# A change to a kernel

A Trainium2 kernel in raw Bass. Each change is traced through the code before it is run; then its result is given, and at the end why.

## The inputs

From the reference program:

~~~python
D_MODEL = 1024
BATCH = 1
SEQ = 1024
DEPTH = 1
GRID_W = 64
CTX_LEN = 256
RET_HEADS = 4
RET_DV = D_MODEL // (2 * RET_HEADS)
RET_DK = RET_DV // 2
HG_HEADS = 4
HG_DV = D_MODEL // (2 * HG_HEADS)
HG_DK = HG_DV
RET_QK_W = RET_HEADS * RET_DK
RET_V_W = RET_HEADS * RET_DV
HG_K_W = HG_HEADS * HG_DK
HG_V_W = HG_HEADS * HG_DV
PROJ_WIDTHS = (RET_QK_W, RET_QK_W, RET_V_W, RET_V_W, HG_K_W, HG_K_W, HG_K_W, HG_V_W, HG_V_W)
PROJ_W = sum(PROJ_WIDTHS)
CHUNK = 64
ROPE_BASE = 10000.0
EPS = 1e-6
N_EXPERTS = 32
TOP_K = 4
D_FF = D_MODEL
SWIGLU_LIMIT = 7.0
SWIGLU_ALPHA = 1.702
MOE_BLOCK = 128
kernel_name = "hybrid_retention_hgrn2_moe_dit"
_drawn_inputs = setup_inputs
def setup_inputs(seed: int = 0) -> dict:
    key = jax.random.key(seed)
    ks = jax.random.split(key, 20)
    f32 = jnp.float32
    sd = D_MODEL ** -0.5
    nrm = lambda k, s: jax.random.normal(k, s, f32)
    return {
        "x": nrm(ks[0], (BATCH, SEQ, D_MODEL)),
        "c": nrm(ks[1], (BATCH, D_MODEL)),
        "ctx": nrm(ks[2], (BATCH, CTX_LEN, D_MODEL)),
        "c_ctx": nrm(ks[3], (D_MODEL,)),
        "w_ada": nrm(ks[4], (DEPTH, D_MODEL, 6 * D_MODEL)) * sd,
        "b_ada": nrm(ks[5], (DEPTH, 6 * D_MODEL)) * 0.02,
        "norm_mix_w": 1.0 + 0.02 * nrm(ks[6], (DEPTH, D_MODEL)),
        "norm_ffn_w": 1.0 + 0.02 * nrm(ks[7], (DEPTH, D_MODEL)),
        "w_in": nrm(ks[8], (DEPTH, D_MODEL, PROJ_W)) * sd,
        "w_out": nrm(ks[9], (DEPTH, D_MODEL, D_MODEL)) * sd,
        "hg_lb": nrm(ks[10], (DEPTH + 1, 2, HG_K_W)) * 0.5,
        "hg_norm_w": 1.0 + 0.02 * nrm(ks[11], (DEPTH, HG_DV)),
        "router_w": nrm(ks[12], (DEPTH, D_MODEL, N_EXPERTS)) * sd,
        "router_b": nrm(ks[13], (DEPTH, N_EXPERTS)) * 0.01,
        "w1": nrm(ks[14], (DEPTH, N_EXPERTS, D_MODEL, 2 * D_FF)) * sd,
        "b1": nrm(ks[15], (DEPTH, N_EXPERTS, 2 * D_FF)) * 0.02,
        "w2": nrm(ks[16], (DEPTH, N_EXPERTS, D_FF, D_MODEL)) * (D_FF ** -0.5),
        "b2": nrm(ks[17], (DEPTH, N_EXPERTS, D_MODEL)) * 0.02,
        "norm_final_w": 1.0 + 0.02 * nrm(ks[18], (D_MODEL,)),
    }
def setup_inputs(seed=0):
    import zlib
    import numpy as np
    out = dict(_drawn_inputs(seed))
    spreads = {}
    factors = {'hg_lb': 2.714,
     'hg_norm_w': 2.982,
     'router_b': 2.855,
     'b1': 6.587,
     'b2': 8.0,
     'norm_final_w': 2.874}
    for name, (base, spread) in spreads.items():
        noise = np.random.default_rng([zlib.crc32(name.encode()), seed]).standard_normal(out[name].shape)
        drawn = base * np.exp(spread * noise) if base else spread * noise
        out[name] = jnp.asarray(drawn.astype(out[name].dtype))
    for name, factor in factors.items():
        out[name] = (out[name] * factor).astype(out[name].dtype)
    return out
~~~

## The kernel

This version passes the check below. Parts that the changes do not touch are left out, as marked.

~~~python
from contextlib import ExitStack
import numpy as np
import concourse.bass as bass
from concourse import mybir
F32 = mybir.dt.float32
F32R = mybir.dt.float32r
U32 = mybir.dt.uint32
I32 = mybir.dt.int32
ALU = mybir.AluOpType
ACT = mybir.ActivationFunctionType
AX = mybir.AxisListType
P = 128
D = 1024
KT = D // P
CTX, SEQ = 256, 1024
CT, LT = CTX // P, SEQ // P
NT = CT + LT
N = CTX + SEQ
HEADS = 4
# ... lines 20 to 22 left out
NE = 32
TOPK = 4
EPS = 1e-6
CAP = 256
LIMIT = 7.0
PARTS = SEQ // CAP
UNITS = NE + TOPK * SEQ // CAP
SLOTS = 4
WSLOT = 2048
PIECES, RING = 12, 4
# ... lines 33 to 38 stand in the diff
    f = np.float32
    out = {"ident": np.eye(P, dtype=f)}
    t = np.arange(SEQ)
    inv = 10000.0 ** (-np.arange(RDK // 4) / (RDK // 4))
    ang = np.concatenate([(t // 64)[:, None] * inv, (t % 64)[:, None] * inv], 1)
    out["cos"] = np.cos(ang).astype(f).reshape(LT, P, HALF).transpose(1, 0, 2).reshape(P, LT * HALF)
    out["sin"] = np.sin(ang).astype(f).reshape(LT, P, HALF).transpose(1, 0, 2).reshape(P, LT * HALF)
    h = np.arange(HEADS)
# ... lines 47 to 58 left out
    out["scanmask"] = np.tile((np.arange(N) % P != 0).astype(f)[None], (P, 1))
# ... lines 60 to 71 left out
    def __init__(self, engine, sem, base=0):
        self.engine, self.sem, self.base, self.n = engine, sem, base, 0
# ... lines 74 to 82 left out
class Machine:
    def __init__(self, nc, ctx):
        self.nc, self.ctx, self.sem_ctx, self.sems = nc, ctx, ctx, []
    def sb(self, name, shape, dt=F32):
        return self.ctx.enter_context(self.nc.sbuf_tensor(name, shape, dt))
    def sb_twice(self, name, shape):
        at = -(-self.nc.sbuf_base // 32) * 32
# ... lines 90 to 93 left out
    def sem(self, name):
        self.sems.append(self.sem_ctx.enter_context(self.nc.semaphore(name)))
        return self.sems[-1]
# ... lines 97 to 105 left out
def modulate(nc, m, dram, keep):
    with ExitStack() as ctx:
# ... lines 108 to 129 left out
        squared = t.sem("squared")
        ms_ready = t.sem("ms_ready")
        root_ready = t.sem("root_ready")
# ... lines 133 to 145 left out
        slots, landed, released = keep["slots"], keep["landed"], keep["released"]
        uT, lb, oml = keep["uT"], keep["lb"], keep["oml"]
# ... lines 148 to 152 left out
        def _(sp):
# ... lines 154 to 176 left out
        def _(act):
# ... lines 178 to 198 left out
        def _(v):
# ... lines 200 to 232 left out
            v.wait_ge(evacuated, 2 * NT)
            for k in range(KT):
                for b, (a, z) in enumerate([(CTX, N), (0, CTX)]):
                    v.tensor_scalar(uT[:, k, a:z], uT[:, k, a:z], acol[:, k, b:b + 1], bcol[:, k, b:b + 1], ALU.mult, ALU.add).then_inc(keep["u_ready"], 1)
        @block.tensor
        def _(pe):
# ... lines 239 to 243 left out
            def columns(k):
                n = 3 * k
                pe.wait_ge(landed[n % SLOTS], 16 * (n // SLOTS + 1))
                for j in range(16):
                    mm = pe.matmul(pa[:, 2 * j:2 * j + 2], slots[n % SLOTS][:, j * P:(j + 1) * P], sc[:, :, k],
                                   start=(k == 0 and j == 0), stop=(k == KT - 1), skip_group_check=True)
                mm.then_inc(released[n % SLOTS], 1)
# ... lines 251 to 259 left out
            for k in range(KT):
                columns(k)
                if 1 <= k <= NT // 2:
# ... lines 263 to 266 left out
            for j in range(8):
                n = PLAN.index((2 if j >= 4 else 1, KT - 1))
                pe.wait_ge(released[n % SLOTS], n // SLOTS + 1)
# ... lines 270 to 272 left out
def project(pe, out, uT, tile, w, cols):
    for k in range(KT):
        mm = pe.matmul(out, uT[:, k, tile * P:(tile + 1) * P], w[:, k, cols], start=(k == 0), stop=(k == KT - 1))
    return mm
def hgrn2(nc, m, dram, keep):
    with ExitStack() as ctx:
        t = Machine(nc, ctx).stage(keep)
        HT = LT // 2
        HN = HT * P
        NL = len(LEVELS)
# ... lines 283 to 290 stand in the diff
        wq = t.sb("h_wq", [P, NL, HN])
        val = [t.sb(f"h_val{i}", [P, NT, P]) for i in range(2)]
        gate = t.sb("h_gate", [P, LT, P])
        o = t.sb("h_o", [P, LT, P])
        ktok = [t.sb(f"h_ktok{d}", [P, NT, P]) for d in range(2)]
        cumb = ktok[0][:].rearrange("p i n -> p (i n)")
        state = [t.sb(f"h_state{d}", [P, LT + 1, P]) for d in range(2)]
        total = t.sb("h_total", [P, 2, NT])
# ... lines 299 to 302 left out
        bound = t.sb("h_bound", [P, HEADS, 2, 3])
        masks = t.sb("h_masks", [P, NM, P])
        picked = t.sb("h_picked", [P, NM, P])
        nw = t.sb("h_nw", [P, P])
        qdec = [slots[2][:, d * SEQ:(d + 1) * SEQ] for d in range(2)]
        q = [slots[3][:, i * SEQ:(i + 1) * SEQ] for i in range(2)]
        W = [slots[i // 2][:, (i % 2) * D:(i % 2 + 1) * D].rearrange("p (k n) -> p k n", k=KT) for i in range(RINGS)]
        pj = [t.ps(f"h_pj{i}") for i in range(2)]
        ps = [t.ps(f"h_ps{i}") for i in range(4)]
        po = t.ps("h_po")
# ... lines 313 to 323 stand in the diff
            sem, count = (("z_done", 6 * h + 3), ("z_done", 6 * h + 6), ("q_done", 2 * h + 2), ("v_done", 3 * h + 3), ("g_done", 2 * h + 2))[i]
            e.wait_ge(S[sem], count)
        def group_read(e, n):
            h, i = divmod(n, GROUPS)
            if i < 6:
                e.wait_ge(S["z_copied"], 6 * h + i + 1)
            elif i < 8:
                e.wait_ge(S["q_ready"], 2 * h + i - 5)
            elif i < 11:
                e.wait_ge(S["v_ready"], 3 * h + i - 7)
            else:
                e.wait_ge(S["gate_part"], 2 * h + i - 10)
        def bank(h, i):
            return pj[(GROUPS * h + i) % 2]
# ... lines 338 to 340 left out
        def _(sp):
            def store(h):
                sp.wait_ge(S["o_ready"], LT * (h + 1))
                sp.dma_start(dram["merged"].rearrange("(i p) n -> p i n", p=P)[:, :, (HEADS + h) * P:(HEADS + h + 1) * P], o[:]).then_inc(S["o_out"], 16)
            for n in range(CHUNKS * HEADS):
                h, i = divmod(n, CHUNKS)
                if i == 1 and h >= 2:
                    store(h - 2)
                if n >= RINGS:
                    chunk_used(sp, n - RINGS)
                at = h * P + (O_ZF, O_ZB, O_HQ, O_HV, O_HG)[i]
                sp.dma_start(W[n % RINGS], win[:, :, at:at + P]).then_inc(w_in[n % RINGS], 16)
                if n == RINGS - 1:
# ... lines 354 to 359 stand in the diff
        @block.tensor
        def _(pe):
            def begin(h, i, chunk):
                n = GROUPS * h + i
                if n >= 2:
                    group_read(pe, n - 2)
                c = CHUNKS * h + chunk
                pe.wait_ge(w_in[c % RINGS], 16 * (c // RINGS + 1))
                return W[c % RINGS]
            def gates_of_keys(h, d, j):
                a, z = RNG[j]
                w = begin(h, 3 * d + j, d)
                for k in range(KT):
                    mm = pe.matmul(bank(h, 3 * d + j)[:, 0:z - a], w[:, k, :], uT[:, k, a:z], start=(k == 0), stop=(k == KT - 1))
                mm.then_inc(S["z_done"], 1)
            def queries(h, j):
                w = begin(h, 6 + j, 2)
                for k in range(KT):
                    mm = pe.matmul(bank(h, 6 + j)[:], w[:, k, :], uT[:, k, CTX + j * 512:CTX + (j + 1) * 512], start=(k == 0), stop=(k == KT - 1))
                mm.then_inc(S["q_done"], 1)
            def values(h, g):
                w = begin(h, 8 + g, 3)
                for i in range(min(4, NT - 4 * g)):
                    mm = project(pe, bank(h, 8 + g)[:, i * P:(i + 1) * P], uT, 4 * g + i, w, slice(0, P))
                mm.then_inc(S["v_done"], 1)
            def output_gates(h, g):
                w = begin(h, 11 + g, 4)
# ... lines 387 to 392 stand in the diff
                if n == 1:
                    pe.wait_ge(S["o_ready"], LT * h)
                pe.wait_ge(S["ktok_ready"], 6 * h + max(0, n - 1))
                for i in range(min(4, NT - 4 * g)):
# ... lines 397 to 399 left out
            def updates(h):
                pe.wait_ge(S["picked"], 2 * LT * h)
                pe.wait_ge(S["v_ready"], 3 * h + 3)
                for n in range(6):
                    d, g = divmod(n, 3)
# ... lines 405 to 407 left out
                    for i in range(min(4, NT - 4 * g)):
                        c = 4 * g + i
                        mm = pe.matmul(ps[n % 4][:, i * P:(i + 1) * P], ktok[d][:, c, :], val[h % 2][:, c, :], start=True, stop=True)
                    mm.then_inc(S["u_done"], 1)
            def scores(h, j):
                half, i = divmod(j, HT)
                two = ps[2 * (j % 2)], ps[2 * (j % 2) + 1]
                if j >= 2:
                    pe.wait_ge(S["picked"], 2 * (LT * h + j - 1))
                if j == 0:
                    pe.wait_ge(S["states"], 2 * (LT + 1) * (h + 1))
                if i == 0:
                    pe.wait_ge(S["lev_ready"], 2 * h + half + 1)
                c = slice(i * P, (i + 1) * P)
                pe.matmul(two[0][:, 0:P], wk[:, NL, c], q[h % 2][:, j * P:(j + 1) * P], start=True, stop=True)
                for l, hl in enumerate(LEVELS[:2]):
# ... lines 424 to 427 left out
                for r in range(1, NM):
                    mm = pe.matmul(two[r // 4][:, (r % 4) * P:(r % 4 + 1) * P], wk[:, r + 1, c], wq[:, r + 1, c], start=True, stop=True)
                mm.then_inc(S["s_done"], 1)
            def output(h, j):
                if j == 0:
                    pe.wait_ge(S["dec_ready"], 4 * h + 4)
                pe.wait_ge(S["st_ready"], LT * h + j + 1)
                if j == HT:
                    pe.wait_ge(S["o_ready"], LT * h + HT)
                out = po[:, (j % HT) * P:(j % HT + 1) * P]
                pe.matmul(out, st[j % 2][:], val[h % 2][:, CT + j, :], start=True, stop=False)
                for d in range(2):
                    mm = pe.matmul(out, qdec[d][:, j * P:(j + 1) * P], state[d][:, j, :], start=False, stop=(d == 1))
                mm.then_inc(S["o_done"], 1)
            pe.wait_ge(keep["u_ready"], 2 * KT)
            for h in range(-1, HEADS):
                now, more = h >= 0, h + 1 < HEADS
                if now:
                    for j in range(HT):
                        scores(h, j)
                        if j:
# ... lines 449 to 456 stand in the diff
                    for j in range(3):
                        gates_of_keys(h + 1, 1, j)
                if now:
                    for j in range(HT, LT):
                        scores(h, j)
                        if j > HT:
# ... lines 463 to 468 stand in the diff
                    queries(h + 1, 1)
                    for g in range(3):
                        values(h + 1, g)
                        turn_keys(h + 1, 2 * g)
# ... lines 473 to 477 left out
        def _(act):
            def copy_z(h, n):
                d, j = divmod(n, 3)
                a, z = RNG[j]
                act.wait_ge(S["z_done"], 6 * h + n + 1)
                if h >= 2 and n == 0:
                    act.wait_ge(S["lev_ready"], 2 * (h - 1))
                act.activation(key[h % 2][d][:, a:z], bank(h, n)[:, 0:z - a], ACT.Copy).then_inc(S["z_copied"], 1)
            def logs(h):
                for d in range(2):
                    act.wait_ge(S["z_copied"], 6 * h + 3 * d + 3)
                    act.activation(key[h % 2][d][:], key[h % 2][d][:], ACT.Sigmoid).then_inc(S["z_sig"], 1)
                for d in range(2):
                    act.wait_ge(S["z_sig"], 2 * h + d + 1)
                    if h >= 2:
                        act.wait_ge(S["lev_sub"], 8 * NL * (h - 1))
                    act.activation(cum[h % 2][d][:], key[h % 2][d][:], ACT.Ln, scale=bound[:, h, d, 1:2], bias=bound[:, h, d, 0:1]).then_inc(S["logf"], 1)
            def decays(h):
                c = cum[h % 2]
# ... lines 497 to 502 left out
                act.wait_ge(S["o_done"], LT * h)
# ... lines 504 to 513 left out
            def value(h, g):
                act.wait_ge(S["v_done"], 3 * h + g + 1)
                if h >= 2:
                    act.wait_ge(S["o_done"], LT * (h - 1))
                n = min(4, NT - 4 * g)
                act.activation(val[h % 2][:, 4 * g:4 * g + n, :], bank(h, 8 + g)[:, 0:n * P].rearrange("p (i n) -> p i n", i=n), ACT.Copy).then_inc(S["v_ready"], 1)
            def turned_keys(h, n):
                d, g = divmod(n, 3)
                m_ = min(4, NT - 4 * g)
                act.wait_ge(S["turned"], 6 * h + n + 1)
                act.wait_ge(S["u_done"], 6 * h)
                act.wait_ge(S["exped"], 6 * h + 6)
                act.activation(ktok[d][:, 4 * g:4 * g + m_, :], tb[n % 2][:, 0:m_ * P].rearrange("p (i n) -> p i n", i=m_), ACT.Copy).then_inc(S["ktok_ready"], 1)
            def gate_sig(h, g):
# ... lines 528 to 533 stand in the diff
                    for x in (wk, wq):
                        act.activation(x[:, l, :], x[:, l, :], ACT.Exp).then_inc(S["lev_exp"], 1)
            def roots(h, half):
                act.wait_ge(S["o_done"], LT * h + (half + 1) * HT)
                act.wait_ge(S["o_ready"], LT * h)
                for j in range(half * HT, half * HT + HT):
                    if h or j:
                        act.wait_ge(S["squared"], LT * h + j)
                    act.activation(sq[:], po[:, (j % HT) * P:(j % HT + 1) * P], ACT.Square, accum_out=ms[:, j:j + 1]).then_inc(S["squared"], 1)
                act.wait_ge(S["squared"], LT * h + (half + 1) * HT)
                act.activation(ms[:, half * HT:(half + 1) * HT], ms[:, half * HT:(half + 1) * HT], ACT.Sqrt, scale=1.0 / P, bias=eps[:]).then_inc(S["root_ready"], 1)
            act.wait_ge(S["eps_set"], 1)
            act.wait_ge(S["bounds"], 3)
            for h in range(-1, HEADS):
                now, more = h >= 0, h + 1 < HEADS
                if more:
                    copy_z(h + 1, 0)
                if now:
                    roots(h, 0)
# ... lines 553 to 564 stand in the diff
                    logs(h + 1)
                if now:
                    roots(h, 1)
                if more:
                    decays(h + 1)
# ... lines 570 to 579 left out
        def _(g):
            c3 = lambda x, a=0, z=N: x[:, a:z].rearrange("p (i n) -> p i n", n=P)
            def decays(h):
                c = cum[h % 2]
                g.wait_ge(S["cumulated"], 2 * h + 1)
                g.wait_ge(S["turned"], 6 * h)
                g.tensor_tensor(c3(kdec[0]), c3(c[0])[:, :, P - 1:P].to_broadcast((P, NT, P)), c3(c[0]), ALU.subtract).then_inc(S["pool_sub"], 1)
# ... lines 587 to 589 left out
                g.wait_ge(S["o_done"], LT * h)
                g.tensor_tensor(c3(qdec[1], 0, SEQ), c3(cumb, CTX)[:, :, P - 1:P].to_broadcast((P, LT, P)), c3(c[1], CTX), ALU.subtract).then_inc(S["pool_sub"], 1)
            def levels(h, half):
                c = cum[h % 2]
                g.wait_ge(S["s_done"], LT * h + half * HT)
                for l, hl in enumerate(LEVELS):
                    nb = HN // (2 * hl)
                    fwd, bwd = (view(c[d][:, CTX + half * HN:CTX + (half + 1) * HN], hl) for d in range(2))
# ... lines 598 to 600 left out
                    for out, x, y in ((k4[:, :, 0], mf, fwd[:, :, 0]), (k4[:, :, 1], bwd[:, :, 1], mb),
                                      (q4[:, :, 0], mb, bwd[:, :, 0]), (q4[:, :, 1], fwd[:, :, 1], mf)):
                        g.tensor_tensor(out, x, y, ALU.subtract).then_inc(S["lev_sub"], 1)
# ... lines 604 to 611 left out
        def _(v):
            c = Steps(v, S["dve"])
            def cumulate(h, d):
                v.wait_ge(S["logf"], 2 * h + d + 1)
                if d == 0:
                    v.tensor_tensor_scan(cum[h % 2][0][:], scan[:], cum[h % 2][0][:], 0.0, ALU.mult, ALU.add).then_inc(S["cumulated"], 1)
# ... lines 618 to 624 left out
            def queries(h):
                for j in range(2):
                    v.wait_ge(S["q_sig"], 2 * h + j + 1)
                    at = slice(j * 512, (j + 1) * 512)
                    v.tensor_tensor(q[h % 2][:, at], bank(h, 6 + j)[:], q[h % 2][:, at], ALU.mult).then_inc(S["q_ready"], 1)
            def decayed(h, n):
                to, by = ((kdec[0][:], key[h % 2][0][:]), (kdec[1][:], key[h % 2][1][:]), (qdec[0], q[h % 2]), (qdec[1], q[h % 2]))[n]
# ... lines 632 to 643 left out
            def levels(h, half):
                lo = half * HN
                k0, k1 = (key[h % 2][d][:, CTX + lo:CTX + lo + HN] for d in range(2))
                at = 4 * NL * h + half * 2 * NL
# ... lines 648 to 655 left out
                    v.tensor_tensor(wq[:, l, :], wq[:, l, :], q[h % 2][:, lo:lo + HN], ALU.mult).then_inc(S["lev_ready" if l == NL - 1 else "lev_mul"], 1)
            def states(h):
# ... lines 658 to 660 left out
                for d in range(2):
                    v.wait_ge(S["u_done"], 6 * h + 3 * d + 3)
                    U = lambda i: ps[(3 * d + i // 4) % 4][:, (i % 4) * P:(i % 4 + 1) * P]
                    x, a = state[d], total[:, d, :]
                    s.link(v.tensor_copy(x[:, LT, :], U(d)))
                    first, order = (0, range(LT - 1)) if d == 0 else (LT - 1, range(LT - 1, 0, -1))
                    s.link(v.scalar_tensor_tensor(x[:, first, :], x[:, LT, :], a[:, 1 - d:2 - d], U(1 - d), ALU.mult, ALU.add))
                    for j in order:
                        to = j + 1 if d == 0 else j - 1
                        s.link(v.scalar_tensor_tensor(x[:, to, :], x[:, j, :], a[:, CT + j:CT + j + 1], U(CT + j), ALU.mult, ALU.add))
                assert s.n == 2 * (LT + 1)
            def pick(h, j):
                n = LT * h + j
                v.wait_ge(S["s_done"], n + 1)
                if n:
                    v.wait_ge(S["st_ready"], n)
                v.tensor_tensor(picked[:, 0:4, :], ps[2 * (j % 2)][:].rearrange("p (r n) -> p r n", r=4), masks[:, 0:4, :], ALU.mult).then_inc(S["picked"], 1)
                v.tensor_tensor(picked[:, 4:NM, :], ps[2 * (j % 2) + 1][:, 0:(NM - 4) * P].rearrange("p (r n) -> p r n", n=P), masks[:, 4:NM, :], ALU.mult).then_inc(S["picked"], 1)
                v.wait_ge(S["picked"], 2 * n + 2)
                if n >= 2:
                    v.wait_ge(S["o_done"], n - 1)
                v.tensor_reduce(st[j % 2][:], picked[:].rearrange("p r n -> p n r"), AX.X, ALU.add).then_inc(S["st_ready"], 1)
            def finish(h, half):
                sl = slice(half * HT, half * HT + HT)
                v.wait_ge(S["root_ready"], 2 * h + half + 1)
                c.link(v.reciprocal(ms[:, sl], ms[:, sl]))
                v.wait_ge(S["gate_ready"], 2 * h + 2)
                v.wait_ge(S["o_out"], 16 * h)
                for j in range(half * HT, half * HT + HT):
                    v.scalar_tensor_tensor(o[:, j, :], po[:, (j % HT) * P:(j % HT + 1) * P], ms[:, j:j + 1], gate[:, j, :], ALU.mult, ALU.mult).then_inc(S["o_ready"], 1)
            v.memset(eps[:], EPS).then_inc(S["eps_set"], 1)
            v.wait_ge(keep["lb_ready"], 2)
            for n, (src, sign) in enumerate([(keep["lb"], 1.0), (keep["oml"], 1.0), (keep["oml"], -1.0)]):
# ... lines 694 to 696 left out
            for h in range(-1, HEADS):
                now, more = h >= 0, h + 1 < HEADS
# ... lines 699 to 705 left out
                if more:
# ... lines 707 to 709 left out
                if more:
# ... lines 711 to 713 left out
                if more:
# ... lines 715 to 717 left out
                if more:
                    decayed(h + 1, 0)
                    decayed(h + 1, 1)
                    queries(h + 1)
                    decayed(h + 1, 2)
                    decayed(h + 1, 3)
                    levels(h + 1, 0)
# ... lines 725 to 730 stand in the diff
        KH = KT // 2
        uT, ulo, slots, slots_r = keep["uT"], keep["uT_r"], keep["slots"], keep["slots_r"]
        uhi = t.sb("p_uhi", [P, KT, N], F32R)
        whi = [t.sb(f"p_whi{i}", [P, WSLOT], F32R) for i in range(SLOTS)]
# ... lines 735 to 766 stand in the diff
                        if i == first and k % KH == 0:
                            pe.wait_ge(S["w_low"], 2 * n + k // KH + 1)
                        tok, w = slice(i * P, (i + 1) * P), slice(k % KH * 512, (k % KH + 1) * 512)
                        pe.matmul(out[:], uhi[:, k, tok], whi[s][:, w], start=(k == 0), stop=False)
                        pe.matmul(out[:], uhi[:, k, tok], slots_r[s][:, w], start=False, stop=False)
                        mm = pe.matmul(out[:], ulo[:, k, tok], whi[s][:, w], start=False, stop=(k == KT - 1))
                    mm.then_inc(S["done"], 1)
        @block.scalar
        def _(act):
            def high(n, half):
                i = (2 * n + half) % SLOTS
                act.wait_ge(w_in[i], 16 * ((2 * n + half) // SLOTS + 1))
                act.activation(whi[i][:], slots[i][:], ACT.Copy).then_inc(S["w_high"], 1)
            def high_rows(i):
                tok = slice(i * P, (i + 1) * P)
                act.activation(uhi[:, :, tok], uT[:, :, tok], ACT.Copy).then_inc(S["u_high"], 1)
# ... lines 783 to 793 stand in the diff
                    act.activation(to[:, i - first, :], pb[x % 4][:], ACT.Copy).then_inc(S["taken"], 1)
            act.wait_ge(S["taken"], BASE[-1])
        @block.vector
        def _(v):
            def low(n, half):
                i = (2 * n + half) % SLOTS
                v.wait_ge(S["w_high"], 2 * n + half + 1)
                v.tensor_tensor(slots_r[i][:], slots[i][:], whi[i][:].bitcast(F32), ALU.subtract).then_inc(S["w_low"], 1)
            def low_rows(i):
                tok = slice(i * P, (i + 1) * P)
                v.wait_ge(S["u_high"], i + 1)
                v.tensor_tensor(ulo[:, :, tok], uT[:, :, tok], uhi[:, :, tok].bitcast(F32), ALU.subtract).then_inc(S["u_low"], 1)
# ... lines 806 to 808 left out
            for i in range(1, NT):
# ... lines 810 to 813 left out
def retention(nc, m, dram, keep):
    with ExitStack() as ctx:
        t = Machine(nc, ctx).stage(keep)
        rv, rqk, rg = keep["rv"], keep["rqk"], keep["rg"]
# ... lines 818 to 820 left out
        kd = [t.sb(f"r_kd{i}", [P, NT, P]) for i in range(2)]
# ... lines 822 to 840 left out
        S = {x: t.sem("r_" + x) for x in names}
# ... lines 842 to 846 left out
        def _(sp):
# ... lines 848 to 855 left out
        def _(pe):
# ... lines 857 to 871 left out
            def updates(h):
# ... lines 873 to 875 left out
                for g in range(3):
                    for i in range(4 if g < 2 else 2):
                        mm = pe.matmul(pu[g][:, i * P:(i + 1) * P], kd[h % 2][:, 4 * g + i, :], rv[:, 4 * g + i, h * P:(h + 1) * P], start=True, stop=True)
                    mm.then_inc(S["u_done"], 1)
            def scores(h, g):
# ... lines 881 to 884 left out
                for i in range(4):
                    mm = pe.matmul(ps[:, i * P:(i + 1) * P], kT[h % 2][:, 4 * g + i, :], qT[h % 2][:, 4 * g + i, :], start=True, stop=True)
                mm.then_inc(S["s_done"], 1)
            def outputs(h):
                pe.wait_ge(S["states_ready"], h + 1)
                for g in range(2):
# ... lines 891 to 894 left out
                    for i in range(4):
                        j = 4 * g + i
                        pe.matmul(po[g][:, i * P:(i + 1) * P], qdT[h % 2][:, j, :], state[h % 2][:, j, :], start=True, stop=False)
                        mm = pe.matmul(po[g][:, i * P:(i + 1) * P], st[:, j, :], rv[:, CT + j, h * P:(h + 1) * P], start=False, stop=True)
# ... lines 899 to 915 left out
        def _(g):
            t.clear_stale(g)
        @block.gpsimd
        def _(g):
            t.clear_stale(g)
        @block.scalar
        def _(act):
# ... lines 923 to 982 left out
        def _(v):
# ... lines 984 to 1004 left out
            def states(h):
# ... lines 1006 to 1009 left out
                U = lambda b, i: pu[i // 4][b * RDK:(b + 1) * RDK, (i % 4) * P:(i % 4 + 1) * P]
# ... lines 1011 to 1026 left out
                v.tensor_tensor(st[:, 4 * g:4 * g + 4, :], ps[:].rearrange("p (i n) -> p i n", i=4), decay[:, h].unsqueeze(1).to_broadcast((P, 4, P)), ALU.mult).then_inc(S["st_ready"], 1)
# ... lines 1028 to 1032 left out
                    v.scalar_tensor_tensor(o[:, h, j, :], po[j // 4][:, (j % 4) * P:(j % 4 + 1) * P], ms[h % 2][:, j:j + 1], sig[h % 2][:, j, :], ALU.mult, ALU.mult).then_inc(S["o_ready"], 1)
# ... lines 1034 to 1047 left out
def route(nc, m, dram, keep):
    with ExitStack() as ctx:
# ... lines 1050 to 1086 left out
        more = t.sb("o_more", [NE, 3, PARTS])
# ... lines 1088 to 1091 left out
        py = [t.ps(f"o_py{j}", [P, 2, 512]) for j in range(2)]
# ... lines 1093 to 1097 left out
        S = {n: t.sem("o_" + n) for n in names}
# ... lines 1099 to 1143 left out
        def _(pe):
# ... lines 1145 to 1154 left out
            def project_out(i):
                if i >= 2:
                    pe.wait_ge(S["h_ready"], i - 1)
                for k in range(KT):
# ... lines 1159 to 1162 left out
                    for n in range(2):
# ... lines 1164 to 1167 left out
                        mm = pe.matmul(out, mlo[i % 2][:, k, :], whi[k // 2][:, w], start=False, stop=(k == KT - 1))
                mm.then_inc(S["y_done"], 1)
            def logits(i):
# ... lines 1171 to 1177 left out
                for k in range(KT):
                    if k % 4 == 0:
                        pe.wait_ge(S["vT_ready"], 2 * i + k // 4 + 1)
                    mm = pe.matmul(pl[:, 0:NE], vT[:, k, :], rw[:, k, :], start=(k == 0), stop=(k == KT - 1))
# ... lines 1182 to 1211 left out
        def _(act):
            def high_rows(i):
                for n in range(2):
                    act.wait_ge(S["m_turned"], 2 * i + n + 1)
                    act.activation(mhi[i % 2][:, 4 * n:4 * n + 4, :], tb[n][:].rearrange("p (k n) -> p k n", k=4), ACT.Copy).then_inc(S["mhi_ready"], 1)
# ... lines 1217 to 1259 left out
        def _(v):
            c = Steps(v, S["dve"])
            def low_rows(i):
                for n in range(2):
                    v.wait_ge(S["mhi_ready"], 2 * i + n + 1)
                    at = (slice(None), slice(4 * n, 4 * n + 4), slice(None))
# ... lines 1266 to 1354 left out
            c.link(v.memset(more[0:1, 0, 0:1], 1.0))
            v.tensor_reduce(n_parts[:], more[:, 0, :], AX.X, ALU.add).then_inc(S["unit_step"], 1)
# ... lines 1357 to 1359 left out
            c.link(v.tensor_tensor(more[:, 2, :], cnt[:, 1:2].to_broadcast((NE, PARTS)), iota[:, 0:PARTS], ALU.add))
            for j in range(PARTS):
                c.did(v.tensor_scalar(mine[:, j, :], iota[:, 0:UNITS], more[:, 2, j:j + 1], more[:, 0, j:j + 1], ALU.is_equal, ALU.mult))
# ... lines 1363 to 1366 left out
            c.did(v.tensor_scalar(units[:, 1, :], mine[:, 0, :], more[:, 1, 0:1], None, ALU.mult))
            c.link(v.tensor_scalar(units[:, 3, :], mine[:, 0, :], begin_all[:, 0:1], None, ALU.mult))
            for j in range(1, PARTS):
                c.did(v.scalar_tensor_tensor(units[:, 1, :], mine[:, j, :], more[:, 1, j:j + 1], units[:, 1, :], ALU.mult, ALU.add))
                c.link(v.scalar_tensor_tensor(units[:, 3, :], mine[:, j, :], begin_all[:, j:j + 1], units[:, 3, :], ALU.mult, ALU.add))
            v.sem_inc(S["unit_step"], 1)
            for at in range(NE, P, NE):
                c.did(v.tensor_copy(keep["own"][at:at + NE], keep["own"][0:NE]))
# ... lines 1375 to 1382 left out
        def _(g):
# ... lines 1384 to 1387 left out
                    g.wait_ge(S["dest_ready"], n // TOPK + 1)
                    g.wait_ge(S["pairs_ready"], n // TOPK + 1)
                g.indirect_dma_start(dram["lists"], bass.IndirectOffsetOnAxis(ap=desti[:, n:n + 1], axis=0),
                                     pairs[:, n // TOPK, n % TOPK, :], None).then_inc(S["scattered"], 16)
# ... lines 1392 to 1399 stand in the diff
    at = SBUF_TOP
    def top(name, shape, dt=F32):
        nonlocal at
        at -= 4 * int(np.prod(shape[1:]))
        return nc.alloc_sbuf_tensor_at(name, shape, dt, offset=at)
# ... lines 1405 to 1408 left out
    keep["top"] = at
def load_piece(sp, dram, keep, raw, i, e):
    w = (dram["w1"] if i < 8 else dram["w2"])[0][e, :, :].rearrange("a (k p) n -> p (a k) n", p=P)
    if i < 8:
        col = (i // 2 % 2) * D + (i // 4) * 512
        w = w[:, i % 2 * (KT // 2):(i % 2 + 1) * (KT // 2), col:col + 512]
        to = raw[:].rearrange("p (k n) -> p k n", k=KT // 2)
    else:
        w = w[:, 2 * (i - 8):2 * (i - 8) + 2, :]
        to = raw[:].rearrange("p (k n) -> p k n", k=2)
    sp.dma_start(to, w).then_inc(keep["w_in"][i], 16)
def experts(nc, m, dram, keep):
    with ExitStack() as ctx:
        t = Machine(nc, ctx).stage(keep)
        NB = CAP // P
        KH = KT // 2
        more = [t.sb_twice(f"e_slot{i}", [P, WSLOT]) for i in range(SLOTS, PIECES)]
        raw = keep["slots"] + [x[0] for x in more]
        wlo = keep["slots_r"] + [x[1] for x in more]
        whi, yo, bias = keep["whi"], keep["yo"], keep["bias"]
        pick1, pick2 = keep["pick"]
        w_in = keep["w_in"]
# ... lines 1431 to 1446 left out
        S = {n: t.sem("e_" + n) for n in names}
# ... lines 1448 to 1450 left out
        FIRST, GROUPS = 2, 8
# ... lines 1452 to 1460 left out
        def groups_of(nb):
            step = 2 if nb == 1 else 1
            first = 0 if nb == 1 else NB
# ... lines 1464 to 1467 left out
        def _(sp):
# ... lines 1469 to 1488 left out
        def _(g):
            def load_lists(u):
                at = g.value_load(U[0:1, bass.ds(u + 3 * UNITS, 1)], min_val=0, max_val=NE * SEQ - CAP)
# ... lines 1492 to 1537 left out
        def _(pe):
# ... lines 1539 to 1546 left out
            with pe.Fori(0, n_units) as u:
                cnt = count_of(pe, u)
                base = u * GROUPS + FIRST
                def body(nb):
# ... lines 1551 to 1566 left out
                    def products(i, b):
# ... lines 1568 to 1573 left out
                        for k in range(KH):
                            w = slice(k * 512, (k + 1) * 512)
                            kk = i % 2 * KH + k
                            mm = three(out[:, b, :], xhi, xlo, kk, slice(b * P, (b + 1) * P), whi[i % RING][:, w], wlo[i][:, w], kk == KT - 1)
                        return mm
                    def up(i):
                        for b in range(nb):
                            mm = products(i, b)
# ... lines 1582 to 1592 left out
                    def down(i, between=None):
                        pe.wait_ge(S["wlo_made"], u * PIECES + (i + 1))
                        for j in range(2):
                            out = acc[Y_ACC[j]]
                            for b in range(nb):
                                if i == 8:
                                    pe.matmul(out[:, b, :], pick2[:], bias[:, j * 512:(j + 1) * 512], start=True, stop=False)
                                for k in range(2):
                                    w = slice(k * D + j * 512, k * D + (j + 1) * 512)
                                    kk = 2 * (i - 8) + k
                                    mm = three(out[:, b, :], ahi, alo, kk, slice(b * P, (b + 1) * P), whi[i % RING][:, w], wlo[i][:, w], kk == KT - 1)
# ... lines 1604 to 1636 left out
        def _(act):
# ... lines 1638 to 1686 left out
        def _(v):
# ... lines 1688 to 1696 left out
            def low_part(to, hi, k4, b, g, count, step):
                v.wait_ge(S["hi_made"], count)
                at = (slice(None), slice(4 * k4, 4 * k4 + 4), slice(b * P, (b + 1) * P))
# ... lines 1700 to 1779 left out
def finish(nc, m, dram, keep):
    with ExitStack() as ctx:
# ... lines 1782 to 1786 left out
        w_in, squared, ms_ready, root_ready, inv_ready, ready, out = (t.sem("f_" + n) for n in ("w_in", "squared", "ms_ready", "root_ready", "inv_ready", "ready", "out"))
# ... lines 1788 to 1790 left out
        def _(sp):
            for i in range(LT):
                sp.dma_start(x[:, i, :], dram["sum"][i * P:(i + 1) * P, :]).then_inc(x_in[i], 16)
            sp.dma_start(nw[:], dram["norm_final_w"].rearrange("(a n) -> a n", a=1).to_broadcast((P, D))).then_inc(w_in, 16)
# ... lines 1795 to 1799 left out
        def _(act):
            for i in range(LT):
                act.wait_ge(x_in[i], 16)
                if i:
                    act.wait_ge(squared, i)
                act.activation(sq[:], x[:, i, :], ACT.Square, accum_out=ms[:, i:i + 1]).then_inc(squared, 1)
            for i in range(LT):
                act.wait_ge(ms_ready, i + 1)
                act.activation(ms[:, i:i + 1], ms[:, i:i + 1], ACT.Sqrt).then_inc(root_ready, 1)
        @block.vector
        def _(v):
            v.wait_ge(w_in, 16)
            for i in range(LT):
                r = ms[:, i:i + 1]
                v.wait_ge(squared, i + 1)
                v.tensor_scalar(r, r, 1.0 / D, EPS, ALU.mult, ALU.add).then_inc(ms_ready, 1)
            for i in range(LT):
                r = ms[:, i:i + 1]
                v.wait_ge(root_ready, i + 1)
# ... lines 1819 to 1821 left out
IN = ["x", "c", "ctx", "c_ctx", "w_ada", "b_ada", "norm_mix_w", "norm_ffn_w", "w_in", "w_out", "hg_lb",
      "hg_norm_w", "router_w", "router_b", "w1", "b1", "w2", "b2", "norm_final_w"]
def build(nc, dram, stages=99):
    with ExitStack() as ctx:
        m = Machine(nc, ctx)
        dram["ada_rows"] = nc.dram_tensor("ada_rows", [1, 4 * D], F32, kind="Internal").ap()
        dram["v_rows"] = nc.dram_tensor("v_rows", [SEQ, D], F32, kind="Internal").ap()
        dram["sum"] = nc.dram_tensor("sum", [SEQ + CAP, D], F32, kind="Internal").ap()
        dram["lists"] = nc.dram_tensor("lists", [NE * SEQ, 2], F32, kind="Internal").ap()
        dram["merged"] = nc.dram_tensor("merged", [SEQ, D], F32, kind="Internal").ap()
# ... lines 1832 to 1838 stand in the diff
        )
# ... lines 1840 to 1848 stand in the diff
        keep["own"] = m.sb("own", [P, UNITS])
        with ExitStack() as mix:
            t = Machine(nc, mix)
            keep["ret_o"] = t.sb("ret_o", [P, HEADS, LT, P])
            keep["hg_o"] = t.sb("hg_o", [P, LT, HEADS * P])
# ... lines 1854 to 1865 left out
    arrays, dram = {}, {}
# ... lines 1867 to 1875 left out
~~~

## The check

Each version is built for the chip and then run in the instruction-level simulator with its race detector on. The run must end, and the outputs must be finite and agree with the reference within bounds. A version can fail by a data race, a semaphore race, a deadlock, NaN or inf, wrong values, a read of memory that it has not written, or a refusal by the build. The simulator fills memory that was never written with NaN and refuses most reads of bytes that still belong to an earlier tile.

## Change 1, to the kernel above

~~~diff
--- before.py
+++ after.py
@@ -33,6 +33,7 @@
 SBUF_TOP = 229344
 LEVELS = [64, 32, 16, 8, 4, 2, 1]
 FINE = LEVELS[2:]
+EARLY = 4
 O_RQ, O_RK, O_RV, O_RG, O_HQ, O_ZF, O_ZB, O_HV, O_HG = 0, 256, 512, 1024, 1536, 2048, 2560, 3072, 3584
 def constants():
     p = np.arange(P)
@@ -283,8 +284,9 @@
         NM = len(FINE) + 1
         CHUNKS, RINGS, GROUPS = 5, 4, 13
         slots, uT, ident = keep["slots"], keep["uT"], keep["ident"]
-        key = [[t.sb(f"h_key{i}{d}", [P, N]) for d in range(2)] for i in range(2)]
-        cum = [[t.sb(f"h_cum{i}{d}", [P, N]) for d in range(2)] for i in range(2)]
+        over = lambda name, n: nc.alloc_sbuf_tensor_at(name, [P, N], F32, offset=keep["rqk_at"] + 4 * N * n)
+        key = [[over(f"h_key0{d}", d) for d in range(2)], [t.sb(f"h_key1{d}", [P, N]) for d in range(2)]]
+        cum = [[over(f"h_cum0{d}", 2 + d) for d in range(2)], [t.sb(f"h_cum1{d}", [P, N]) for d in range(2)]]
         scan = t.sb("h_scan", [P, N])
         kdec = [t.sb(f"h_kdec{d}", [P, N]) for d in range(2)]
         wk = t.sb("h_wk", [P, NL + 1, HN])
@@ -313,11 +315,12 @@
         tb = [t.ps("h_tb"), po]
         names = """const_in dve eps_set bounds z_done z_copied z_sig logf q_done q_sig q_ready v_done v_ready g_done g_sig gate_part gate_ready
         cumulated keys_ready pool_sub exped dec_ready turned ktok_ready u_done states lev_sum lev_sub lev_exp lev_mul lev_ready s_done
-        picked st_ready o_done squared root_ready o_ready o_out""".split()
+        picked st_ready o_done squared root_ready o_ready o_out rows_done rows_taken""".split()
         S = {x: t.sem("h_" + x) for x in names}
         w_in = [t.sem(f"h_w_in{i}") for i in range(RINGS)]
         win = dram["w_in"][0].rearrange("(k p) n -> p k n", p=P)
         RNG = [(0, CTX), (CTX, CTX + 512), (CTX + 512, N)]
+        assert nc.sbuf_base <= keep["rqk_at"]
         block = ctx.enter_context(nc.Block())
         def chunk_used(e, n):
             h, i = divmod(n, CHUNKS)
@@ -354,6 +357,10 @@
                     sp.dma_start(masks[:].rearrange("p a b -> p (a b)"), dram["masks"]).then_inc(S["const_in"], 16)
                     sp.dma_start(scan[:], dram["scanmask"]).then_inc(S["const_in"], 16)
                     sp.dma_start(nw[:], dram["hg_norm_w"].to_broadcast((P, P))).then_inc(S["const_in"], 16)
+            for half in range(2):
+                for n in range(2):
+                    chunk_used(sp, CHUNKS * HEADS - RINGS + 2 * half + n)
+                load_row_weights(sp, dram, keep, 0, half)
             store(HEADS - 2)
             store(HEADS - 1)
             sp.wait_ge(S["o_out"], 16 * HEADS)
@@ -387,6 +394,19 @@
                 for i in range(4):
                     mm = project(pe, bank(h, 11 + g)[:, i * P:(i + 1) * P], uT, CT + 4 * g + i, w, slice(0, P))
                 mm.then_inc(S["g_done"], 1)
+            def early_rows(x):
+                n = GROUPS * HEADS + x
+                if x < 2:
+                    group_read(pe, n - 2)
+                else:
+                    pe.wait_ge(S["rows_taken"], x - 1)
+                i = NT - EARLY + x
+                for k in range(KT):
+                    half, kk = divmod(k, KT // 2)
+                    if x == 0 and kk == 0:
+                        pe.wait_ge(keep["p_w_in"][half], 16)
+                    mm = pe.matmul(pj[n % 2][:], uT[:, k, i * P:(i + 1) * P], slots[half][:, kk * 512:(kk + 1) * 512], start=(k == 0), stop=(k == KT - 1))
+                mm.then_inc(S["rows_done"], 1)
             def turn_keys(h, n):
                 d, g = divmod(n, 3)
                 pe.wait_ge(S["dec_ready"], 4 * h + d + 1)
@@ -449,8 +469,13 @@
                             output(h, j - 1)
                 if more:
                     gates_of_keys(h + 1, 0, 0)
+                else:
+                    early_rows(0)
                 if now:
                     output(h, HT - 1)
+                if not more:
+                    early_rows(1)
+                    early_rows(2)
                 if more:
                     gates_of_keys(h + 1, 0, 1)
                     gates_of_keys(h + 1, 0, 2)
@@ -463,6 +488,8 @@
                             output(h, j - 1)
                 if more:
                     queries(h + 1, 0)
+                else:
+                    early_rows(3)
                 if now:
                     output(h, LT - 1)
                 if more:
@@ -528,6 +555,12 @@
                 act.wait_ge(S["g_done"], 2 * h + g + 1)
                 act.wait_ge(S["o_ready"], LT * h)
                 act.activation(gate[:, 4 * g:4 * g + 4, :], bank(h, 11 + g)[:].rearrange("p (i n) -> p i n", i=4), ACT.Sigmoid).then_inc(S["g_sig"], 1)
+            def early_rows(x):
+                act.wait_ge(S["rows_done"], x + 1)
+                if x == 0:
+                    act.wait_ge(S["lev_ready"], 2 * (HEADS - 1))
+                    act.wait_ge(S["lev_sub"], 8 * NL * (HEADS - 1))
+                act.activation(keep["rqk"][:, NT - EARLY + x, :], pj[(GROUPS * HEADS + x) % 2][:], ACT.Copy).then_inc(S["rows_taken"], 1)
             def levels(h, half, which):
                 for l in which:
                     act.wait_ge(S["lev_sub"], 8 * NL * h + half * 4 * NL + 4 * l + 4)
@@ -553,12 +586,19 @@
                     levels(h, 1, range(0, 2))
                 if more:
                     copy_z(h + 1, 1)
+                else:
+                    early_rows(0)
                 if now:
                     levels(h, 1, range(2, 5))
                 if more:
                     copy_z(h + 1, 2)
+                else:
+                    early_rows(1)
                 if now:
                     levels(h, 1, range(5, NL))
+                if not more:
+                    early_rows(2)
+                    early_rows(3)
                 if more:
                     for n in range(3, 6):
                         copy_z(h + 1, n)
@@ -725,6 +765,11 @@
                     gates(h + 1, 0)
                     states(h + 1)
                     gates(h + 1, 1)
+ROW_JOBS = [O_RQ, O_RV, O_RG]
+def load_row_weights(sp, dram, keep, n, half):
+    i = (2 * n + half) % SLOTS
+    w = dram["w_in"][0].rearrange("(k p) n -> p k n", p=P)[:, half * (KT // 2):(half + 1) * (KT // 2), ROW_JOBS[n]:ROW_JOBS[n] + 512]
+    sp.dma_start(keep["slots"][i][:].rearrange("p (k n) -> p k n", k=KT // 2), w).then_inc(keep["p_w_in"][i], 16)
 def project_retention(nc, m, dram, keep):
     with ExitStack() as ctx:
         t = Machine(nc, ctx).stage(keep)
@@ -735,32 +780,30 @@
         pb = [t.ps(f"p_pb{i}") for i in range(4)]
         names = "u_high u_low w_high w_low done taken".split()
         S = {x: t.sem("p_" + x) for x in names}
-        w_in = [t.sem(f"p_w_in{i}") for i in range(SLOTS)]
-        JOBS = [(O_RQ, keep["rqk"], 0), (O_RV, keep["rv"], 0), (O_RG, keep["rg"], CT)]
-        BASE = [0, NT, 2 * NT, 2 * NT + LT]
-        win = dram["w_in"][0].rearrange("(k p) n -> p k n", p=P)
+        w_in = keep["p_w_in"]
+        JOBS = [(keep["rqk"], 0, NT - EARLY), (keep["rv"], 0, NT), (keep["rg"], CT, NT)]
+        BASE = [0, NT - EARLY, 2 * NT - EARLY, 2 * NT - EARLY + LT]
         assert nc.sbuf_base <= keep["ret_top"]
         block = ctx.enter_context(nc.Block())
         @block.sync
         def _(sp):
-            for n, (at, _, _) in enumerate(JOBS):
+            for n in (1, 2):
+                if n == 2:
+                    sp.wait_ge(S["done"], BASE[1])
                 for half in range(2):
-                    i = (2 * n + half) % SLOTS
-                    if n >= 2:
-                        sp.wait_ge(S["done"], BASE[n - 1])
-                    sp.dma_start(slots[i][:].rearrange("p (k n) -> p k n", k=KH), win[:, half * KH:(half + 1) * KH, at:at + 512]).then_inc(w_in[i], 16)
+                    load_row_weights(sp, dram, keep, n, half)
         @block.gpsimd
         def _(g):
             t.clear_stale(g)
         @block.tensor
         def _(pe):
-            for n, (_, _, first) in enumerate(JOBS):
-                for i in range(first, NT):
+            for n, (_, first, end) in enumerate(JOBS):
+                for i in range(first, end):
                     x = BASE[n] + i - first
                     out = pb[x % 4]
                     if x >= 4:
                         pe.wait_ge(S["taken"], x - 3)
-                    if n == 0:
+                    if n < 2:
                         pe.wait_ge(S["u_low"], i + 1)
                     for k in range(KT):
                         s = (2 * n + k // KH) % SLOTS
@@ -783,11 +826,13 @@
             high_rows(0)
             high(0, 0)
             high(0, 1)
-            for n, (_, to, first) in enumerate(JOBS):
-                for i in range(first, NT):
+            for n, (to, first, end) in enumerate(JOBS):
+                for i in range(first, end):
                     x = BASE[n] + i - first
-                    if n == 0 and i + 1 < NT:
+                    if n == 0:
                         high_rows(i + 1)
+                    if n == 0 and i >= end - EARLY + 1:
+                        high_rows(i + EARLY)
                     if n + 1 < len(JOBS) and i - first in (2, 3):
                         high(n + 1, i - first - 2)
                     act.wait_ge(S["done"], x + 1)
@@ -1392,8 +1437,9 @@
             g.wait_ge(S["scattered"], 16 * TOPK * LT)
 def resident(nc, keep):
     at = SBUF_TOP
-    for name, tiles in (("rv", NT), ("rqk", NT), ("rg", LT)):
+    for name, tiles in (("rqk", NT), ("rv", NT), ("rg", LT)):
         at -= 4 * tiles * HEADS * P
+        keep[name + "_at"] = at
         keep[name] = nc.alloc_sbuf_tensor_at(name, [P, tiles, HEADS * P], F32, offset=at)
     keep["ret_top"] = at
 def shared(nc, keep):
@@ -1832,7 +1878,7 @@
         slots = [m.sb_twice(f"slot{i}", [P, WSLOT]) for i in range(SLOTS)]
         keep = dict(
             stale=Machine(nc, ExitStack()), slots=[x[0] for x in slots], slots_r=[x[1] for x in slots],
-            landed=[m.sem(f"landed{i}") for i in range(SLOTS)], released=[m.sem(f"released{i}") for i in range(SLOTS)],
+            p_w_in=[m.sem(f"p_w_in{i}") for i in range(SLOTS)], landed=[m.sem(f"landed{i}") for i in range(SLOTS)], released=[m.sem(f"released{i}") for i in range(SLOTS)],
             ident=m.sb("ident", [P, P]), const_in=m.sem("const_in"),
             lb=m.sb("lb", [P, 8]), oml=m.sb("oml", [P, 8]), lb_ready=m.sem("lb_ready"), emptied=m.sem("emptied"), bound_part=m.sem("bound_part"), u_ready=m.sem("u_ready"), w_out_in=[m.sem(f"w_out_in{i}") for i in range(SLOTS)], hg_in=m.sem("hg_in"),
             w_in=[m.sem(f"w_in{i}") for i in range(PIECES)],
@@ -1840,9 +1886,9 @@
         with ExitStack() as mix:
             keep["uT"], keep["uT_r"] = Machine(nc, mix).sb_twice("uT", [P, KT, N])
             modulate(nc, m, dram, keep)
+            resident(nc, keep)
             if stages >= 1:
                 hgrn2(nc, m, dram, keep)
-            resident(nc, keep)
             if stages >= 2:
                 project_retention(nc, m, dram, keep)
         keep["units"] = m.sb("units", [1, 4 * UNITS], I32)
~~~

### Trace

1. The diff, hunk by hunk.
   - `EARLY = 4` is added.
   - `key[0]` and `cum[0]` move to fixed offsets from `keep["rqk_at"]`.
   - hgrn2 gains semaphores `rows_done` and `rows_taken`, and an assert on `sbuf_base`.
   - The sync queue loads the job 0 weights into `slots[0]` and `slots[1]` at the end of hgrn2.
   - PE `early_rows(x)` writes the `pj` banks, and is called at three places in the last head.
   - ACT `early_rows(x)` copies `pj` to `rqk` tiles 6 to 9, interleaved with `levels`.
   - `load_row_weights` is new. In `project_retention` `JOBS`, `BASE`, the sync loop, the `u_low` wait and the order of `high_rows` change.
   - `resident` reorders its tensors and runs before hgrn2. `p_w_in` becomes a semaphore list in `keep`.

2. Overlay space. `resident` starts at 229344. `rqk` takes 4·10·4·128 = 20480 bytes, so `rqk_at` = 208864. `rv` ends at 188384 and `rg` at 172000. Each overlay is 4·1280 = 5120 bytes per partition, and four of them fill 20480 exactly. Other hgrn2 tiles may reach over `rv` and `rg`, which are not written until later; the assert allows up to `rqk_at`. The total of the hgrn2 tiles cannot be formed from the printed lines, but four tiles leave the bump region.

3. Do early rows overwrite live `cum[0]`? Tiles 6 to 9 cover bytes 12288 to 20480, which lie in `cum[0][0]` and `cum[0][1]`. Heads 0 and 2 use index 0, and head 3 uses index 1. ACT waits `lev_ready` ≥ 6, which is the second half of head 2, and `lev_sub` ≥ 8·NL·3, all Pool subtractions through head 2. Those are the last printed readers of `cum[0]`. This is ordered by `act.wait_ge(S["lev_sub"], 8 * NL * (HEADS - 1))`.

4. Weights into slots 0 and 1. `W[0]` and `W[1]` are the halves of `slots[0]`; `W[2]` and `W[3]` those of `slots[1]`. With 20 chunks, half 0 waits `chunk_used` 16 and 17, and half 1 waits 18 and 19. These map to `z_done` 24, `q_done` 8, `v_done` 12 and `g_done` 8, the last users of the rings. Slots 2 and 3 hold `qdec` and `q` and stay untouched. PE waits `p_w_in[half]` ≥ 16 before the first read of each half.

5. PSUM reuse. For x = 0, n = 52 and `group_read(pe, 50)` gives h = 3, i = 11, so `gate_part` ≥ 7. For x = 1 it is ≥ 8. For x = 2 and 3 PE waits `rows_taken` ≥ 1 and 2. Banks alternate 0, 1, 0, 1 on both engines. The operands are fp32 in SBUF with a 512-column output, one bank, and ACT evacuates to SBUF, all legal.

6. Can head 3 deadlock? ACT runs `roots(3,0)`, which needs `o_done` 28, and PE's `output(h, HT - 1)` comes after `early_rows(0)`, which needs nothing from that ACT step. ACT then takes row 0, and PE's `early_rows(2)` gets `rows_taken` 1. ACT `early_rows(3)` comes after all of `levels`, so PE can run scores 4 to 7 and outputs 4 to 6 before its own `early_rows(3)`. Output 4 needs `o_ready` from `finish(3,0)`, whose root was made earlier. No cycle appears. On the sync queue, `store(2)` now follows the loads, but those wait only on work of the preceding PE iteration, and `store(1)` is already issued.

7. `p_w_in` counts. Slots 0 and 1 get 16 in hgrn2 and 32 after job 2; slots 2 and 3 get 16 from job 1. `high(n, half)` waits 16, 16, 16, 16, 32, 32. PE has waited for 16 on both before job 2's increments are issued. Job 2's reload waits `done` ≥ `BASE[1]` = 6, after the job 0 matmuls that read slots 0 and 1.

8. `BASE` is 0, 6, 16, 24, matching row counts 6, 10 and 8. ACT still must make `uhi` for all ten rows, since jobs 1 and 2 use rows up to 9.

9. Run the ACT loop for job 0, `first` = 0, `end` = 6. `high_rows(0)` precedes it. The second call starts at `i >= end - EARLY + 1`, which is i = 3.
   - i = 0, 1, 2: rows 1, 2, 3.
   - i = 3: rows 4, then 7.
   - i = 4: rows 5, then 8.
   - i = 5: rows 6, then 9.
   
   Thus the order is 0, 1, 2, 3, 4, 7, 5, 8, 6, 9. Every row is covered once, but not in ascending order.

10. Does the consumer know this order? `low_rows(i)` waits `v.wait_ge(S["u_high"], i + 1)`, a count that means "rows 0 to i" only for ascending production. For row 5 the wait is 6, which is met by rows 0, 1, 2, 3, 4 and 7. Row 5 is the seventh increment. Row 6 waits for 7 but is the ninth. Rows 7, 8 and 9 have their data when their counts arrive.

11. Could another wait hold VectorE back? The body of `for i in range(1, NT)` is left out, but it is outside the diff, and PE's `u_low` ≥ i + 1 also presumes ascending rows. After row 7, ACT runs `high(1, 1)`, waits `done` ≥ 4 and copies row 3 out before it issues `high_rows(5)`. No printed wait makes `low_rows(5)` follow that. VectorE therefore may read `uhi` row 5 before ACT writes it, and writes `ulo` row 5, the same bytes as `uT` row 5, while ACT still has to read them as input. Both pairs are unordered accesses between ACT and VectorE.

12. Consequences. The early read finds `uhi` bytes not yet written in this stage, and `uT` row 5 is replaced before its high part is made. Bad values or an unwritten read would be symptoms of the same missing order.

13. Weighing. Overlays, slot reuse, PSUM banks and the head 3 interleaving all close. The `u_high` count against the permuted `high_rows` order does not: rows 5 and 6 are unordered whatever the timing. A data race on `uhi` and `uT` is forecast as the first failure, with an unwritten read as the nearest alternative.

Verdict before the run: it fails with a data race (chance of passing: 4 in 100).

### Result

The version read memory that it had not written, or went out of bounds.

~~~text
RuntimeError: Attempt to read data for sbuf tensor p_uhi (id: 67) accessed memory that's potentially conflicting with
  - h_key10 (line 88, 
~~~

## Trying a fix

Steps 9 to 11 found this fault. `p_uhi` in the message is `uhi`: `low_rows(5)` passes `u_high` at 6 before row 5 is copied, so some of its bytes still belong to `h_key10`. The rest is cut. Ascending production on ACT repairs every counted consumer.

~~~diff
--- before.py
+++ after.py
@@ -831,7 +831,6 @@
                     x = BASE[n] + i - first
                     if n == 0:
-                        high_rows(i + 1)
-                    if n == 0 and i >= end - EARLY + 1:
-                        high_rows(i + EARLY)
+                        for row in range(i + 1 + max(0, i - end + EARLY - 1), i + 2 + max(0, i - end + EARLY)):
+                            high_rows(row)
                     if n + 1 < len(JOBS) and i - first in (2, 3):
                         high(n + 1, i - first - 2)
~~~

The six iterations now produce rows 1, 2, 3, then 4 and 5, 6 and 7, 8 and 9. Each count of `u_high` again means an ascending prefix, and ten increments remain. Before each wait on `done` the next row is already issued, so no new cycle arises. No space is added. The left-out VectorE lines or a second fault in the overlays could still show, but the printed counts close. Chance of passing: 90 in 100.

The patched version passed the check.

The run confirms that ascending rows remove the refused read; the patched version was not run on a chip. The message names no row: that it was row 5 is an inference. The patch cures the fault and gives up no part of the change. VectorE could instead follow ACT's order, but PE's `pe.wait_ge(S["u_low"], i + 1)` would then need the same care, and part of VectorE's loop is left out.

## Why change 1 failed

The deciding rule comes from the code: a bare count stands for rows 0 to i only while rows are produced in ascending order. Before the change, `high_rows(i + 1)` on each job 0 iteration but the last kept that order. A chip would be harmed too (not run): the Trainium skill's architecture page states that engines run in parallel and are ordered only by semaphores, so VectorE could subtract stale data.

The trace in hindsight. Steps 9 to 11 reached the cause. Step 13 chose the wrong first failure: "A data race on `uhi` and `uT` is forecast as the first failure, with an unwritten read as the nearest alternative."

Step 12 already had "`uhi` bytes not yet written in this stage". The printed line `uhi = t.sb("p_uhi", [P, KT, N], F32R)`, in a new stage after hgrn2's `with` block has closed, together with the stated refusal of reads of an earlier tile's bytes, pointed to a refused read of unwritten memory. Between rows 7 and 5 ACT still issues `high(1, 1)`, waits for `done` 4 and copies row 3 out, which makes a read of row 5 while it is unwritten likely.

The second hazard in step 11, `ulo` overwriting `uT` row 5 before ACT reads it, has the same cause. The patched version lacks it, since ACT reads row 5 before it raises the count to 6.

To carry over. When a change permutes the order in which a producer fills rows, recheck every consumer whose wait is a count meaning "rows 0 to i". If the early read lands in a freshly allocated buffer over released tiles, expect the simulator's refusal of another tile's bytes as a likely first report.
